# Transformer layer with mixer branches and expert-choice mixture-of-experts feed-forward

A Trainium2 kernel in Tile, and a series of changes to it. Each change is traced through the code, then its result is given.

Mixer branches (`MemUnit`, `GqaUnit`, `NaUnit`) run first, and their projection is added to the residual stream and normalised into `X1`. A router then picks 64 tokens for each of 16 experts: `rounds` finds the largest affinities, `cut` is the threshold, and matmuls of the masks `msk` with `tri_t` and `ones_h` accumulate slot numbers in the PSUM tile `cnp`. For each pair of experts, one-hot matmuls gather the tokens into `XS`, `gate_up` and `down` run against weights taken from `ring`, and `combine` scatters the products back into the residual accumulators before the last normalisation. The framework derives the waits between engines from the reads and writes of each tile, and a tag's `bufs` limits how many of its tiles are alive. The body runs under `tc.manual_schedule()`.

## The inputs

The reference program's inputs, by name, type and shape:

~~~text
x: float32 [1, 512, 1024]
mem: float32 [1, 256, 1024]
w_in: float32 [1, 1024, 5888]
b_gate: float32 [1, 3072]
na_rpb: float32 [1, 8, 15, 31]
gqa_q_gain: float32 [1, 64]
gqa_k_gain: float32 [1, 64]
w_mem_kv: float32 [1, 1024, 1024]
w_branch: float32 [1, 3, 512, 1024]
w_out: float32 [1, 1024, 1024]
ln1_g: float32 [1, 1024]
ln1_b: float32 [1, 1024]
w_router: float32 [1, 1024, 16]
w_gate_up: float32 [1, 16, 1024, 2048]
w_down: float32 [1, 16, 1024, 1024]
ln2_g: float32 [1, 1024]
ln2_b: float32 [1, 1024]
~~~

## The kernel

This version passes the check below. Parts that the changes do not touch are left out, as marked.

~~~python
import math
from contextlib import ExitStack
import concourse.bass as bass
import concourse.tile as tile
from concourse import mybir
from concourse.masks import make_identity
from concourse._compat import with_exitstack
F32 = mybir.dt.float32
F32R = mybir.dt.float32r
F16 = mybir.dt.float16
I32 = mybir.dt.int32
AF = mybir.ActivationFunctionType
ALU = mybir.AluOpType
AX = mybir.AxisListType
PSUM = bass.MemoryType.PSUM
P = 128
D = 1024
S = 512
KD = 8
NT = 4
NEXP = 16
CAP = 64
DN_ALPHA = 2.0 ** 0.25
LN_EPS = 1e-5
RMS_EPS = 1e-6
NEG = -1e30
RSQRT_SEED = float(0x5F3759DF)
N_UNITS = 74
RING = ("E0", "A2", "A3", "A0", "A1", "B0", "B1", "A8", "P", "PT", "A4", "raw", "VS", "A5", "A6", "G0a", "G0b", "G1a", "lo", "X",
        "A7", "G1b", "N", "bf")
ONCE = ("G1a", "G1b", "lo")
LEAVE = {"N": 10, "bf": 10}
PAIRED = {"X": ("hi3", "lo2"), "N": ("hm", "hiB")}
STAY = ("Ma", "Mb", "hi", "t", "tmp", "oh", "lo", "G1a", "G1b")
QUADS = (("E0", "A2", "A3", "A0"), ("A1", "B0", "B1", "A8"), ("P", "PT", "A4", "raw"), ("VS", "A5", "A6", "G0a"), ("G0b", "X", "A7"),
         ("N", "bf"))
PAIRS = tuple(q[i:i + 2] for q in QUADS for i in range(0, len(q) - 1, 2))
PLACES = sum(QUADS[1:5] + QUADS[:1] + QUADS[5:], ())
LAST_ROWS = "bf"
OWN_ROWS = "N"
N_SINGLE = 49
N_PAIR = N_SINGLE + len(RING) - len(ONCE)
WIDTHS = ((0, 1), (N_SINGLE, 2), (N_PAIR, 4), (112, 2), (181, 1))
N_EARLY = 12
HOMES = {30: "E0", 31: "A5", 32: "A6", 33: "bf", N_UNITS - 1: "A7"}
X_SCALE = 1024.0
A_SCALE = 16384.0
# ... lines 48 to 82 left out
def layer_kernel(ctx: ExitStack, tc: tile.TileContext, xt, xn, first0, wu, bgate, rpb, gains, wrt,
# ... lines 84 to 86 left out
    def dump(name, ap):
        if name in dbg:
            nc.sync.dma_start(dbg[name], ap)
    cp = ctx.enter_context(tc.tile_pool(name="cp", bufs=1))
    sp = ctx.enter_context(tc.tile_pool(name="sp", bufs=4, side="right"))
    rp = ctx.enter_context(tc.tile_pool(name="rp", bufs=1))
    mixers, ends, pools = ExitStack(), ExitStack(), {}
    mp = mixers.enter_context(tc.tile_pool(name="mp", bufs=1, reuse_waits="tile"))
    ps = ctx.enter_context(tc.tile_pool(name="ps", bufs=1, space=PSUM))
    ctx.enter_context(tc.manual_schedule())
    def R(tag, shape, name, dt=F32, bufs=None):
        return pools.get(tag, rp if tag in STAY else mp).tile(shape, dt, name=name, tag=tag, bufs=bufs)
# ... lines 99 to 101 left out
    PS_BUFS = {"mm": 3, "S0": 1, "S1": 1, "T0": 1, "T1": 1, "Y": 1}
    class Halves:
        def __init__(self, a, b):
            self.t = (a, b)
# ... lines 106 to 113 left out
    def RH(tag, name, dt=F32R):
        return Halves(*(R(tag + c, [P, 4, S], name + c, dt) for c in "ab"))
    turn = {"S": 0, "T": 0}
    def PB(tag, name, shape=(P, 512), ix=None):
        if tag in turn:
            if ix is None:
                ix = turn[tag]
                turn[tag] = 1 - ix
            tag += str(ix)
        return ps.tile(list(shape), F32, name=name, tag=tag, bufs=PS_BUFS[tag])
    def small(shape, name, dt=F32, bufs=2):
        return sp.tile(shape, dt, name=name, tag=name, bufs=bufs)
    def hi_lo(hi, lo, src):
        nc.scalar.copy(hi, src)
        nc.vector.tensor_tensor(lo, src, hi.bitcast(F32), op=ALU.subtract)
# ... lines 129 to 135 left out
    def rsqrt_pool(y, v):
        nc.gpsimd.tensor_tensor(y, v, minus_half[:, :y.shape[-1]], op=ALU.pow)
# ... lines 138 to 144 left out
    def hi_tile(i):
        return R(("hi", "hiB", "hi3")[i % 3], [P, 1024], f"whi{i}", F32R)
    class Stream:
        AHEAD_DMA = 2
# ... lines 149 to 181 left out
        def prefetch(self, n=2):
            while self.ns < min(N_UNITS, self.used + n):
                self._split()
            while self.nd < min(N_UNITS, self.ns + self.AHEAD_DMA):
                self._dma()
# ... lines 187 to 192 left out
    def lo_tile(i):
        if i % 3 == 2:
            return R("lo2", [P, 1024], f"wlo{i}", F32R)
        return twin("lo", F32R)
# ... lines 197 to 201 left out
    def first_part(t, k, o, n):
        return t[k // 4][:, (k % 4) // 2, o + (k % 2) * n:o + (k % 2) * n + n]
    class Mem:
        def __init__(self, t):
            self.t = t
        def __getitem__(self, ix):
            r = first_part(self.t, ix[1], 0, 256)
            return r[:, ix[2]] if len(ix) > 2 else r
# ... lines 210 to 213 left out
    def load_x(c):
        nc.sync.dma_start(xr[c // 2][:, 2 * (c % 2):2 * (c % 2) + 2], xt[:, 2 * c:2 * c + 2])
# ... lines 216 to 227 left out
    def split_x(c):
        hi_lo(xh[:, 2 * c:2 * c + 2], xl[:, 2 * c:2 * c + 2], xr[c // 2][:, 2 * (c % 2):2 * (c % 2) + 2])
    ident = cp.tile([P, P], F32, name="ident")
# ... lines 231 to 246 left out
    table = cp.tile([P, CAP + 48], F32, name="iota_t")
# ... lines 248 to 250 left out
    lnT = cp.tile([P, 5, KD], F32, name="lnT")
    nc.sync.dma_start(lnT[:, :2], lnt)
    gT = cp.tile([P, KD], F32, name="gT")
    nc.gpsimd.tensor_scalar(gT, lnT[:, 0], 1.0 / X_SCALE, None, op0=ALU.mult)
    def t_piece(acc, whi, wlo, rh, rl, nk):
        for k in range(nk):
            w_h, w_l = whi(k), wlo(k)
            nc.tensor.matmul(acc, w_h, rh[:, k], start=(k == 0), stop=False)
            nc.tensor.matmul(acc, w_h, rl[:, k], start=False, stop=False)
            nc.tensor.matmul(acc, w_l, rh[:, k], start=False, stop=(k == nk - 1))
    def t_unit(acc, u, rh, rl):
        h = u[0].rearrange("p (k c) -> p k c", k=KD)
        lo = u[1].rearrange("p (k c) -> p k c", k=KD)
        t_piece(acc, lambda k: h[:, k], lambda k: lo[:, k], rh, rl, KD)
# ... lines 265 to 284 left out
    ST = {}
# ... lines 286 to 330 left out
    def then(*fs):
        return lambda: [f() for f in fs]
    def rope_stages(q, zs, nh, which):
# ... lines 334 to 341 left out
        def s1():
            nc.scalar.activation(sq, z, AF.Square)
        def s2():
            nc.vector.tensor_reduce(ss, sq, axis=AX.X, op=ALU.add)
            nc.vector.tensor_scalar(ss, ss, 1.0 / 64.0, RMS_EPS, op0=ALU.mult, op1=ALU.add)
            rsqrt(rs, ss, sh, sa)
        def s3():
            nc.vector.tensor_tensor(z, z, rs[:, :, None].to_broadcast([P, n, 64]), op=ALU.mult)
            nc.vector.tensor_tensor(z, z, gain_t[:, which, None, :].to_broadcast([P, n, 64]), op=ALU.mult)
        def s4(part):
            z2 = zs.rearrange("p m (h i two) -> p m h i two", i=32, two=2)
            u2 = sqf[:, :n * 64].rearrange("p (m h i two) -> p m h i two", m=NT, i=32, two=2)
# ... lines 354 to 441 left out
    def proj_piece(u, jj, yh, yl, nm):
# ... lines 443 to 446 left out
        return acc
    def g_branch(g, first, pre=None):
        if first:
            ST["macc"] = RH("M", "macc", F32)
# ... lines 451 to 506 left out
    def recip_norm(pt, sm, heads):
        rc = small([P, 2], "rc")
        nc.vector.reciprocal(rc, sm)
        for h in range(2):
            nc.vector.tensor_scalar(heads(h), heads(h), rc[:, h:h + 1], None, op0=ALU.mult)
    class MemUnit:
        GROUP = 1
        def __init__(self, hp, m):
            self.hp, self.m = hp, m
# ... lines 516 to 532 left out
        def norm(self):
            recip_norm(self.p, self.sm, lambda h: self.p[:, h])
        def T(self):
            self.t = PB("T", f"mt{self.hp}{self.m}", (P, 4, P))
            for i in range(4):
                nc.tensor.transpose(self.t[:, i], self.p[:, i // 2, (i % 2) * P:(i % 2 + 1) * P], ident)
        def tev(self):
            self.pt = twin("PT")[:, :512].rearrange("p (k c) -> p k c", k=4)
            nc.vector.tensor_copy(self.pt, self.t)
# ... lines 542 to 548 left out
        def yev(self, _):
            yh, yl = ST["y2"]
            d = (slice(None), slice(2 * self.hp, 2 * self.hp + 2), slice(self.m * P, (self.m + 1) * P))
            hi_lo(yh[d], yl[d], self.y)
    class GqaUnit:
        GROUP = 2
        def __init__(self, hp, m):
            self.hp, self.m = hp, m
# ... lines 557 to 574 left out
        def norm(self):
            recip_norm(self.p, self.sm, lambda h: self.p[:, h])
# ... lines 577 to 583 left out
        def tev(self):
            self.pt = twin("PT").rearrange("p (h k c) -> p h k c", h=2, k=4)
            nc.vector.tensor_copy(self.pt[:, 0], self.t[0])
            nc.scalar.copy(self.pt[:, 1], self.t[1])
# ... lines 588 to 618 left out
    class NaUnit:
        BLK = (0, 1, 3, 4)
        GROUP = 2
        def __init__(self, hp, cp2):
            self.hp, self.cp2 = hp, cp2
            self.id = f"{hp}{cp2}"
# ... lines 625 to 657 left out
        def tev(self):
            self.pt = twin("PT").rearrange("p (h k c) -> p h k c", h=2, k=4)
            nc.vector.tensor_copy(self.pt[:, 0], self.t[0])
            nc.scalar.copy(self.pt[:, 1], self.t[1])
        def PV(self, group):
            self.y = PB("Y", f"ny{self.id}", (P, 4, P))
            for u in group:
                u.products(self.y[:, 2 * (u.cp2 - self.cp2):])
# ... lines 666 to 683 left out
        def __init__(self):
            self.units = []
            self.last = None
            self.ready = []
        def add(self, us):
            self.units += us
# ... lines 690 to 717 left out
        def drain(self):
            while self.step():
                pass
# ... lines 721 to 730 left out
    class Ring:
# ... lines 732 to 743 left out
        def group(self, groups, limit):
            self.limit = limit
            self.pairs = {t: (f"W{PAIRS.index(g[:2])}", 2048 * len(g), 2048 * j) for g in groups for j, t in enumerate(g)}
            for t in PLACES:
                tag, size, at = self.pairs.get(t, (t, 2048, 0))
                if t == "N" and groups is QUADS:
                    pools[tag] = ends.enter_context(tc.tile_pool(name="lp", bufs=1, reuse_waits="tile"))
# ... lines 751 to 783 left out
        def upto(self, n):
            while self.loads and self.n < n and self.free.issuperset(self.loads[0][1]) and self.n < self.limit:
                self.load()
        def more(self, limit):
            self.upto(min(limit, self.n + 1))
        def get(self, *key):
            return self.t.pop(key)
        def done(self, *key):
            tag = self.tag.pop(key)
            if tag not in ONCE and not (tag in LEAVE and self.order.index(key) >= self.leave[tag]):
                self.free.add(tag)
            self.upto(len(self.order))
# ... lines 796 to 824 left out
    aff, pos = (cp.tile([P, NT, NEXP], F32, name=n) for n in ("aff", "pos"))
# ... lines 826 to 830 left out
    id32 = cp.tile([64, 32], F32R, name="id32")
    lnhl = cp.tile([64, P], F32R, name="lnhl")
    def ln_split():
        for i in (0, 32):
            nc.scalar.copy(id32[i:i + 32], ident[i:i + 32, i:i + 32])
        hi_lo(lnhl[0:32], lnhl[32:64], lnr)
# ... lines 837 to 848 left out
    def router_scale():
        nc.vector.tensor_reduce(fold, ident.rearrange("p (j e) -> p e j", e=32)[:, :NEXP], axis=AX.X, op=ALU.add)
        for i, w in enumerate((wg_t, wb_t)):
            nc.vector.tensor_tensor(w, wr_t, lnT[:, i, :, None].to_broadcast([P, KD, NEXP]), op=ALU.mult)
            nc.vector.tensor_reduce(wsum[:, i], w.rearrange("p k e -> p e k"), axis=AX.X, op=ALU.add)
    def router_sums():
        wps.append(PB("mm", "wps")[:, :2 * NEXP])
        nc.tensor.matmul(wps[0], ones_f, wsum.rearrange("p a e -> p (a e)"), start=True, stop=True)
    def router_centre():
        nc.vector.tensor_copy(rb, wps[0][:, NEXP:])
        nc.vector.scalar_tensor_tensor(wg_g[:, :, :NEXP], wps[0][:, None, :NEXP].to_broadcast([P, KD, NEXP]), -1.0 / D, wg_t,
                                       op0=ALU.mult, op1=ALU.add)
# ... lines 861 to 885 left out
    def load_x1(h):
        X1.append(R("M" + "ab"[h], [P, 2, D], f"x1{h}"))
        nc.sync.dma_start(X1[h], xn[:, 2 * h:2 * h + 2])
    def x1(m):
        return X1[m // 2][:, m % 2]
# ... lines 891 to 897 left out
    XT, LG = {}, {}
# ... lines 899 to 911 left out
    def r_groups(m, k0):
        gp = PB("mm", f"lgt{m}{k0}")[:, :P]
        for j in range(4):
            nc.tensor.matmul(gp[32 * j:32 * j + 32], wg_g[:, k0 + j], XT.pop((m, k0 + j)), start=True, stop=True)
        nc.scalar.copy(lgT[m, k0], gp)
    def r_fold(m):
        LG[m] = PB("mm", f"lg{m}")
        for k0 in (0, 4):
            nc.tensor.matmul(LG[m][:, :NEXP], lgT[m, k0], fold, start=(k0 == 0), stop=(k0 == 4))
# ... lines 921 to 926 left out
    def wo_evac(m, acc, c0, n, q):
        x = x1(m)[:, c0:c0 + n]
        nc.vector.scalar_tensor_tensor(x, x, 2.0 * DN_ALPHA, acc[:, :n], op0=ALU.mult, op1=ALU.add)
        nc.vector.bn_stats(st_all[:, m, q], x)
    def row_scale(ms, nq):
        c = slice(ms[0], ms[-1] + 1)
        for m in ms:
# ... lines 934 to 937 left out
        yield
    def affinity(ms):
        ex = {m: LG[m][:, NEXP:2 * NEXP] for m in ms}
        for m in ms:
# ... lines 942 to 959 left out
    nb_t, r13 = rt[:, 21, :NT], rt[:, 21, 8:8 + NT]
    def norm_cols(ms):
        c = slice(ms[0], ms[-1] + 1)
        nc.gpsimd.tensor_scalar(r13[:, c], rs_y[:, c], X_SCALE, None, op0=ALU.mult)
        for m in ms:
            nc.gpsimd.tensor_scalar(nb_t[:, m:m + 1], mvs[:, m, 0:1], r13[:, m:m + 1], -1.0, op0=ALU.mult, op1=ALU.mult)
    def parts(mp):
        t = X1[mp].bitcast(F16)
        return t[:, :, :D], t[:, :, D:]
    def part(i, m):
        return parts(m // 2)[i][:, m % 2]
    normed = {}
    COLS = [slice(h * 512, h * 512 + 512) for h in range(2)]
    def x1_norm(m):
        scaled = dict(bias=nb_t[:, m:m + 1], scale=r13[:, m:m + 1])
        if m == NT - 1:
            normed[m] = n = [R("tmp", [P, 512], f"xn{m}{h}", bufs=2) for h in range(2)]
            for t, c in zip(n, COLS):
                nc.scalar.activation(t, x1(m)[:, c], AF.Identity, **scaled)
            for t, c in zip(n, COLS):
                nc.scalar.copy(part(0, m)[:, c], t)
        else:
            whole = R("hm" if m < 2 else "hiB", [P, D], f"xn{m}")
            normed[m] = [whole[:, c] for c in COLS]
            nc.scalar.activation(whole, x1(m), AF.Identity, **scaled)
            nc.scalar.copy(part(0, m), whole)
    def x1_low(m):
        for t, c in zip(normed.pop(m), COLS):
            nc.gpsimd.tensor_tensor(part(1, m)[:, c], t, part(0, m)[:, c], op=ALU.subtract)
    def wo_part(acc, m, u, kp, c, n, hooks={}):
        h, lo = (x.rearrange("p (k c) -> p k c", k=2) for x in u)
        for k in range(2):
            kk = 2 * kp + k
            hooks.get(kk, lambda: None)()
            nc.tensor.matmul(acc, mhl[m][:, 0, kk], h[:, k, c:c + n], start=(kk == 0), stop=False)
            nc.tensor.matmul(acc, mhl[m][:, 0, kk], lo[:, k, c:c + n], start=False, stop=False)
            nc.tensor.matmul(acc, mhl[m][:, 1, kk], h[:, k, c:c + n], start=False, stop=(kk == KD - 1))
    accs = [PB(("mm", "mm", "mm", "Y")[m], f"wo{m}") for m in range(NT)]
    for kp in range(4):
        u, = ws.take()
# ... lines 1000 to 1013 left out
    def w_rest(m, c, n, q, hooks={}):
        acc = PB("S", f"woc{m}{c}")
        for kp in range(4):
            wo_part(acc[:, :n], m, us[kp], kp, c, n, hooks)
        wo_evac(m, acc, 512 + c, n, q)
    def rounds(src, lead, dst, back):
        for r in range(8):
            win = src[:, lead - 8 * (r + 1) if lead else 0:]
            b = 56 - 8 * r if back else 8 * r
            t = fresh[:, b:b + 8] if back and r == 0 else dst[:, b:b + 8]
            old = fresh[:, 56:] if lead and r == 0 else win
            nc.vector.max(out=t, in_=old)
            yield
# ... lines 1027 to 1029 left out
    def steps(*gens):
        for g in gens:
            next(g, None)
    def all_of(g):
        for _ in g:
            pass
    def keep_warm(n, bank="T"):
        warm2 = PB(bank, "warm2")
        for _ in range(n):
            nc.tensor.matmul(warm2[:, :P], ident, ident, start=True, stop=True)
    w_rest(0, 0, 512, 1, {2: lambda: r_transpose(3, 0), 5: then(lambda: r_groups(2, 0), lambda: r_groups(3, 0))})
    w_rest(1, 0, 512, 1, {2: lambda: r_transpose(0, 4)})
    all_of(row_scale((0, 1), 2))
    norm_cols((0, 1))
    fresh = PB("Y", "fresh")[:48, :192]
    nc.scalar.copy(fresh, a23)
    w_rest(2, 0, 512, 1, {1: lambda: r_transpose(1, 4), 3: then(lambda: r_groups(0, 4), lambda: r_groups(1, 4)),
                          4: then(lambda: r_fold(0), lambda: r_fold(1), lambda: all_of(affinity((0, 1))), lambda: x1_norm(0), lambda: x1_low(0)),
                          7: then(lambda: r_back(0), lambda: r_back(1))})
    seg = rounds(a01, 0, a23[:, 0:64], True)
    all_of(row_scale((2,), 2))
    norm_cols((2,))
    steps(*[seg] * 6)
    w_rest(3, 0, 256, 1, {2: lambda: r_transpose(2, 4), 6: then(lambda: r_groups(2, 4), lambda: x1_norm(1))})
    f2 = affinity((2,))
    def third():
        r_fold(2)
        steps(f2, seg, seg, f2, seg, seg, seg)
    w_rest(3, 256, 256, 2, {1: third, 4: lambda: r_transpose(3, 4, 2)})
    r_rest(3, 4, 2)
    r_transpose(3, 6, 2)
    r_back(2)
    r_rest(3, 6, 2)
    keep_warm(5)
    all_of(row_scale((3,), 3))
    steps(seg)
    f3 = affinity((3,))
    steps(f3, seg, f3)
    r_back(3)
    all_of(seg)
    norm_cols((3,))
    rl = R("t", [P, 6, NT * NEXP], "rl")
    msk = rl[:, 0].bitcast(F16).rearrange("p (m a e) -> p m a e", m=NT, a=2)
    ones_h = rl[:, 1].bitcast(F16)
    cnt = rl[:, 2:4].rearrange("p a (m e) -> p m a e", m=NT)
    nc.gpsimd.memset(ones_h, 1.0)
    zero_h = rl[:, 2].bitcast(F16)
    nc.gpsimd.memset(zero_h, 0.0)
    x1_low(1)
    for m in (2, 3):
        x1_norm(m)
        x1_low(m)
    aff3 = cp.tile([P, NT, NEXP, 3], F16, name="aff3")
    def split_aff():
        both = rl[:, 4:6].rearrange("p a (m e) -> p a m e", m=NT)
        a, b = both[:, 0], both[:, 1]
        nc.gpsimd.tensor_scalar(a, aff, A_SCALE, None, op0=ALU.mult)
        nc.scalar.copy(aff3[:, :, :, 0], a)
        nc.gpsimd.tensor_tensor(b, a, aff3[:, :, :, 0], op=ALU.subtract)
        nc.scalar.copy(aff3[:, :, :, 1], b)
        nc.gpsimd.tensor_tensor(aff3[:, :, :, 2], b, aff3[:, :, :, 1], op=ALU.subtract)
    keep_warm(29)
    mixers.close()
    singles = ExitStack()
    mp = singles.enter_context(tc.tile_pool(name="np", bufs=1, reuse_waits="tile"))
    for t in PLACES:
        R(t, [P, 2048], f"next{t}")
    ring.whole = True
    ring.upto(len(RING))
    dump("aff", aff)
    all_of(rounds(a23, 64, top, False))
    rev = PB("S", "rev")[:NEXP, :64]
    nc.scalar.copy(rev, top[32:48, ::-1])
    nc.vector.scalar_tensor_tensor(rev, rev, 1.0, top[:NEXP], op0=ALU.mult, op1=ALU.max)
    cut = small([NEXP, 1], "cut", bufs=1)
    nc.vector.tensor_reduce(cut, rev, axis=AX.X, op=ALU.min)
    thp = PB("S", "thp")
    nc.tensor.matmul(thp[:, :NEXP], cut.to_broadcast([NEXP, P]), ident[:NEXP, :NEXP], start=True, stop=True)
    cnp = PB("S", "cnp", (P, NT, 2, NEXP))
    nc.tensor.matmul(cnp.rearrange("p m a e -> p (m a e)"), ones_h, zero_h, start=True, stop=False)
    keep_warm(2)
    thb = thp[:, None, :NEXP].to_broadcast([P, NT, NEXP])
    nc.vector.tensor_tensor(msk[:, :, 0], aff, thb, op=ALU.is_gt)
    nc.vector.tensor_tensor(msk[:, :, 1], aff, thb, op=ALU.is_equal)
    for k in range(NT):
        nc.tensor.matmul(cnp[:, :, 1], ones_h, msk[:, k, 0][:, None, :].to_broadcast([P, NT, NEXP]), start=False, stop=False)
    def count(a, b, block, last=False):
        nc.tensor.matmul(a.rearrange("p m a e -> p (m a e)"), tri_t[:, block], b.rearrange("p m a e -> p (m a e)"),
                         start=False, stop=last)
    for d in range(1, NT):
        count(cnp[:, d:], msk[:, :NT - d], 1)
        count(cnp[:, :NT - d], msk[:, d:], 2)
    count(cnp, msk, 0, True)
    keep_warm(3)
    def positions(e):
        nc.vector.tensor_tensor(cnt[:, :, :, e], cnp[:, :, :, e], msk[:, :, :, e], op=ALU.mult)
        nc.vector.tensor_tensor(pos[:, :, e], cnt[:, :, 0, e], cnt[:, :, 1, e], op=ALU.add)
    positions(slice(0, 2))
    split_aff()
    id16 = cp.tile([P, P], F16, name="id16")
    nc.scalar.copy(id16, ident)
    dump("pos", pos)
    OH, XS, GW = {}, {}, {}
    E = NEXP - 1
    late = small([P, 64], "rp16", bufs=1)
    late_used = [0]
    def late_small(n, dt=F32):
        at_ = late_used[0]
        late_used[0] += n
        assert late_used[0] <= 64
        t = late[:, at_:at_ + n]
        return t if dt == F32 else t.bitcast(dt)
    def onehot(pr):
        if pr == E // 2:
            last = R(LAST_ROWS, [P, 2, KD, P], "xslast")
            XS[pr] = last[:, 0]
            OH[pr] = oh = last[:, 1, :NT // 2].rearrange("p a b -> p (a b)").bitcast(F16).rearrange("p (m s) -> p m s", m=NT)
        else:
            OH[pr] = oh = R("oh", [P, NT, P], f"oh{pr}", F16)
        for m in range(NT):
            nc.vector.tensor_tensor(oh[:, m].rearrange("p (e s) -> p e s", e=2),
                                    iota_t[:, None, :CAP].to_broadcast([P, 2, CAP]),
                                    pos[:, m, 2 * pr:2 * pr + 2, None].to_broadcast([P, 2, CAP]), op=ALU.is_equal)
    SIDES = (slice(0, 64), slice(64, 128))
    def first_onehot(i):
        for m in range(NT):
            nc.vector.tensor_tensor(OH[0][:, m, SIDES[i]], iota_t, pos[:, m, i:i + 1].to_broadcast([P, CAP]), op=ALU.is_equal)
    def first_gather(i, f):
        g = PB("mm", f"ga0{f}{i}")[:, :CAP]
        for m in range(NT):
            for a in range(2):
                for r in SIDES:
                    nc.tensor.matmul(g[r], part(a, m)[:, f * P + r.start:f * P + r.stop], OH[0][:, m, SIDES[i]],
                                     start=(a == 0 and m == 0), stop=(a == 1 and m == NT - 1))
        xs = XS[0][:, f, SIDES[i]]
        if f % 2:
            nc.scalar.activation(xs, g, AF.Identity, bias=lnT[:, 1, f:f + 1], scale=gT[:, f:f + 1])
        else:
            nc.vector.tensor_scalar(xs, g, gT[:, f:f + 1], lnT[:, 1, f:f + 1], op0=ALU.mult, op1=ALU.add)
    def gather_block(pr, f):
        oh = OH[pr]
        if pr not in XS:
            XS[pr] = R("hi", [P, KD, P], f"xs{pr}")
        xs = XS[pr]
        g = PB({3: "S", 4: "T"}.get(f, "mm"), f"ga{pr}{f}", ix=int(pr == 0))[:, :P]
        for m in range(NT):
            for i in range(2):
                for r in SIDES if pr == 0 else (slice(0, P),):
                    nc.tensor.matmul(g[r], part(i, m)[:, f * P + r.start:f * P + r.stop], oh[:, m],
                                     start=(i == 0 and m == 0), stop=(i == 1 and m == NT - 1))
        if f % 2:
            nc.scalar.activation(xs[:, f], g, AF.Identity, bias=lnT[:, 1, f:f + 1], scale=gT[:, f:f + 1])
        else:
            nc.vector.tensor_scalar(xs[:, f], g, gT[:, f:f + 1], lnT[:, 1, f:f + 1], op0=ALU.mult, op1=ALU.add)
    def gather_gates(pr):
        oh = OH[pr]
        GW[pr] = gw = small([P, 2], "gw", bufs=2)
        gp = PB("Y", f"gw{pr}")[:, :6]
        for m in range(NT):
            for r in SIDES if pr == 0 else (slice(0, P),):
                nc.tensor.matmul(gp[r], oh[:, m, r], aff3[:, m, 2 * pr:2 * pr + 2].rearrange("p e a -> p (e a)"),
                                 start=(m == 0), stop=(m == NT - 1))
        for j in range(2):
            for b in (0, 64):
                nc.vector.tensor_reduce(gw[b:b + 64, j:j + 1], gp[j * 64:j * 64 + 64, 3 * j:3 * j + 3], axis=AX.X, op=ALU.add)
        nc.vector.tensor_scalar(gw, gw, 0.5 / A_SCALE, None, op0=ALU.mult)
    def gather(pr):
        for f in range(KD):
            gather_block(pr, f)
        gather_gates(pr)
    GU, HT, YP = {}, {}, {}
    def gate_up(e, ks):
        pr, i = divmod(e, 2)
        if ks[0] == 0:
            GU[e] = tuple(PB(t, f"{n}{e}", ix=0 if e == NEXP - 1 and t == "S" else e % 2) for t, n in (("S", "g"), ("T", "u")))
        def half(k, w, b):
            xs = XS[pr][:, k, i * CAP:(i + 1) * CAP]
            for hf in range(2):
                nc.tensor.matmul(GU[e][b][hf * 64:hf * 64 + 64], xs, w[b][:, hf * 512:hf * 512 + 512],
                                 start=(k == 0), stop=(k == KD - 1))
        if e == NEXP - 1 and len(ks) > 1:
            ws_ = [ring.get("gu", e, k) for k in ks]
            for b in range(2):
                for k, w in zip(ks, ws_):
                    half(k, w, b)
            for k in ks:
                ring.done("gu", e, k)
            return
        for k in ks:
            w = ring.get("gu", e, k)
            for b in (1, 0) if (e, k) == (NEXP - 1, 0) else (0, 1):
                half(k, w, b)
            ring.done("gu", e, k)
    def act_h(e):
        g, u = GU.pop(e)
        HT[e] = th = R("t", [P, 512], f"h{e}")
        nc.scalar.activation(th, g, AF.Tanh, scale=0.5)
        nc.vector.scalar_tensor_tensor(th, th, 1.0, g, op0=ALU.add, op1=ALU.mult)
        for c in (slice(0, 256), slice(256, 512)) if e == NEXP - 1 else (slice(0, 512),):
            nc.vector.scalar_tensor_tensor(th[:, c], th[:, c], GW[e // 2][:, e % 2:e % 2 + 1], u[:, c], op0=ALU.mult,
                                           op1=ALU.mult)
    def h_transpose(e):
        h = HT[e]
        tp = PB("mm", f"ht{e}", (P, 4, P))
        for c in range(4):
            nc.tensor.transpose(tp[:, c], h[:, c * P:(c + 1) * P], ident)
        t = R("tmp", [P, 4, P], f"hT{e}", bufs=2)
        HT[e] = t
        nc.vector.tensor_copy(t, tp)
    def half_transpose(h, t, i):
        tp = PB("mm", f"htl{i}", (P, 4, P))
        for c in range(2 * i, 2 * i + 2):
            nc.tensor.transpose(tp[:, c], h[:, c * P:(c + 1) * P], ident)
        nc.scalar.copy(t[:, 2 * i:2 * i + 2], tp[:, 2 * i:2 * i + 2])
    def products(e, ys, first, hooks={}):
        hT = HT.pop(e)
        for k in range(4):
            w = ring.get("dn", e, k)
            for j in range(2):
                hooks.get((k, j), lambda: None)()
                hf, c = divmod(2 * k + j, 4)
                for o in range(2):
                    nc.tensor.matmul(ys[o][o * 64:o * 64 + 64], hT[:, c, hf * 64:hf * 64 + 64],
                                     w[j][:, o * 512:(o + 1) * 512],
                                     start=(first and k == 0 and j == 0), stop=(k == 3 and j == 1))
            ring.done("dn", e, k)
    def down(e, hooks={}):
# ... lines 1257 to 1267 left out
    GT = {}
    def slots_T(pr, other):
        gp = PB("S", f"gT{pr}", (P, NT, P), ix=other)
        for m in range(NT):
            nc.tensor.matmul(gp[:, m], OH[pr][:, m], id16, start=True, stop=True)
        g = R("tmp", [P, NT, P], f"GT{pr}", F32R, bufs=2)
        GT[pr] = g
        nc.scalar.copy(g, gp)
    ACC = {}
    def acc_of(m):
        if m // 2 not in ACC:
            ACC[m // 2] = R("G1a" if m < 2 else "G1b", [P, 2, D], f"acc{m // 2}")
        return ACC[m // 2][:, m % 2]
    def ln_row(row, h, nm, bank="mm", ix=None):
        bc = PB(bank, nm, ix=ix)
        for j in range(4):
            r = 8 * row + 4 * h + j
            nc.tensor.matmul(bc[:, j * P:(j + 1) * P], id32[:, r:r + 1].to_broadcast([64, P]), lnhl, start=True, stop=True)
        return bc
    class Residual:
        def __init__(self):
            self.row = {}
        def rows(self, i, banks=(("mm", None), ("mm", None))):
            for h, (bank, ix) in enumerate(banks):
                self.row[i, h] = ln_row(i, h, f"r1{i}{h}", bank, ix)[:, None, :].to_broadcast([P, 2, 512])
        def part(self, mp, h):
            acc_of(2 * mp)
            return ACC[mp][:, :, h * 512:(h + 1) * 512]
        def add(self, h):
            c = slice(h * 512, (h + 1) * 512)
            for mp in range(2):
                hi, lo = parts(mp)
                nc.vector.tensor_tensor(self.part(mp, h), hi[:, :, c], lo[:, :, c], op=ALU.add)
        def scale(self, h):
            for mp in range(2):
                a = self.part(mp, h)
                nc.vector.scalar_tensor_tensor(a, a, DN_ALPHA / X_SCALE, self.row[0, h], op0=ALU.mult, op1=ALU.mult)
        def shift(self, h):
            for mp in range(2):
                a = self.part(mp, h)
                nc.vector.scalar_tensor_tensor(a, self.row[1, h], DN_ALPHA, a, op0=ALU.mult, op1=ALU.add)
        def finish(self):
            self.rows(0, (("S", 1), ("T", 1)))
            self.rows(1)
            for f in (self.scale, self.shift):
                f(0)
                f(1)
    def combine(pr, other, banks={3: "S", 4: "T"}):
        yh, yl = YP.pop(pr)
        g = GT.pop(pr)
        for i in range(2 * NT):
            m, o = divmod(i, 2)
            c = slice(o * 512, (o + 1) * 512)
            tag = banks.get(i, "mm")
            cb = PB(tag, f"cb{pr}{m}{o}", ix=other if tag in turn else None)
            nc.tensor.matmul(cb, g[:, m], yh[:, c], start=True, stop=False)
# ... lines 1324 to 1326 left out
    HALVES = [(slice(o * 64, o * 64 + 64), slice(o * 512, o * 512 + 512)) for o in range(2)]
# ... lines 1328 to 1356 left out
    def last_own():
        own, half, base = OH[E // 2][:, :, CAP:], ST["half"], ST["base"]
        nc.vector.tensor_copy(ST["pick"], own)
        code = late_small(2, F16)
        for m in range(NT):
            nc.vector.tensor_scalar(code[:, m:m + 1], base, 8.0, 2.0 * m - 8.0, op0=ALU.mult, op1=ALU.add)
# ... lines 1363 to 1369 left out
    class Rows:
        def __init__(self):
            self.sums, self.sq = (late_small(2 * NT).rearrange("p (o m) -> p o m", o=2) for _ in range(2))
            self.nm, self.v, self.y = (late_small(NT) for _ in range(3))
        def slots(self):
            gp = PB("T", "gTe", (P, NT, P), ix=0)
            own = OH[E // 2][:, :, :CAP]
            for m in range(NT):
                for r, _ in HALVES:
                    nc.tensor.matmul(gp[r, m], own[:, m], id16, start=True, stop=True)
            nc.scalar.copy(self.g, gp)
        def match(self):
            oh, prev = OH[E // 2], OH[E // 2 - 1]
            self.mp = mp = PB("mm", "same")[:, :2 * CAP]
            for m in range(NT):
                nc.tensor.matmul(mp[:, CAP:], prev[:, m], oh[:, m, CAP:], start=(m == 0), stop=False)
        def match_own(self):
            oh, mp = OH[E // 2], self.mp
            own = R(OWN_ROWS, [P, 2 * D], "GTe", F32R)
            self.g = own[:, :NT * P].rearrange("p (m s) -> p m s", m=NT)
            self.same, self.same6 = (own[:, NT * P + i * 3 * CAP:NT * P + (i + 1) * 3 * CAP] for i in range(2))
            for r, _ in HALVES:
                for m in range(NT):
                    nc.tensor.matmul(mp[r, :CAP], oh[:, m, :CAP], oh[:, m, CAP:], start=False, stop=(m == NT - 1))
            self.spread_match(self.same, mp[:, :CAP])
            self.spread_match(self.same6, mp[:, CAP:])
        def spread_match(self, t, mp):
            nc.scalar.copy(t[:, CAP:2 * CAP], mp)
            for i in (0, 2):
                nc.gpsimd.tensor_scalar(t[:, i * CAP:(i + 1) * CAP], iota_t, 0.0, None, op0=ALU.mult)
        def add_match(self, t, ys):
            for y in ys:
                for o, (_, c) in enumerate(HALVES):
                    nc.tensor.matmul(ST["fin"], t[:, (1 - o) * CAP:(3 - o) * CAP], y[:, c], start=False, stop=False)
        def down(self):
            ys = PB("Y", f"y{E - 1}a"), PB("T", f"y{E - 1}b", ix=0)
# ... lines 1406 to 1409 left out
        def combine(self, m):
            for o, (_, c) in enumerate(HALVES):
                cb = PB("T" if m % 2 and o else "mm", f"cbe{m}{o}", ix=0)
                nc.tensor.matmul(cb, self.g[:, m], self.yy[:, c], start=True, stop=True)
                a = acc_of(m)[:, c]
                nc.vector.scalar_tensor_tensor(a, a, 1.0, cb, op0=ALU.mult, op1=ALU.add, accum_out=self.sums[:, o, m:m + 1])
            nm = self.nm[:, m:m + 1]
            nc.vector.tensor_scalar(nm, self.sums[:, 0, m:m + 1], self.sums[:, 1, m:m + 1], -1.0 / D, op0=ALU.add, op1=ALU.mult)
            for o, (_, c) in enumerate(HALVES):
                nc.scalar.activation(ST["junk"], acc_of(m)[:, c], AF.Square, bias=nm, accum_out=self.sq[:, o, m:m + 1])
        def take(self, m):
            for r, c in HALVES:
                nc.tensor.matmul(ST["fin"][r], ST["pick"][:, m], acc_of(m)[:, c], start=(m == 0), stop=False)
        def centre(self, m):
            x = acc_of(m)
            nc.vector.scalar_tensor_tensor(x, x, self.nm[:, m:m + 1], ST["g2"], op0=ALU.add, op1=ALU.mult)
        def spread(self):
            nc.vector.tensor_tensor(self.v, self.sq[:, 0], self.sq[:, 1], op=ALU.add)
            nc.vector.tensor_scalar(self.v, self.v, 1.0 / D, LN_EPS, op0=ALU.mult, op1=ALU.add)
            rsqrt_pool(self.y, self.v)
        def finish(self, m):
            x = acc_of(m)
            nc.vector.scalar_tensor_tensor(x, x, self.y[:, m:m + 1], ST["b2"], op0=ALU.mult, op1=ALU.add)
            nc.sync.dma_start(out[:, m], x)
    def last_rows(h, hT):
        fin = ST["fin"]
        t, d = PB("T", "lastst", ix=0)[:, :2], PB("Y", "lastd")[:, :1]
        nc.tensor.matmul(t, ST["pair"], ST["eps2"], start=True, stop=False)
        products(E, (fin, fin), False, {(0, 1): lambda: half_transpose(h, hT, 1)})
        st, mv = late_small(6), late_small(2)
        v, y = (late_small(1) for _ in range(2))
        x = R("t", [P, 512], "lastx")
        nc.vector.bn_stats(st, fin)
        nc.vector.bn_aggr(mv, st)
        nc.tensor.matmul(d, ST["diff"], mv[:, 0:1], start=True, stop=True)
        nc.tensor.matmul(t, ST["pair"], mv, start=False, stop=True)
        nc.vector.tensor_scalar(v, d, d, t[:, 1:2], op0=ALU.mult, op1=ALU.add)
        rsqrt_pool(y, v)
        nc.vector.scalar_tensor_tensor(x, fin, t[:, 0:1], ST["gB"], op0=ALU.subtract, op1=ALU.mult)
        nc.vector.scalar_tensor_tensor(x, x, y, ST["bB"], op0=ALU.mult, op1=ALU.add)
        nc.gpsimd.indirect_dma_start(out.rearrange("p m (h n) -> (p m h) n", h=2),
                                     bass.IndirectOffsetOnAxis(ap=ST["rowat"], axis=0), x, None,
                                     bounds_check=2 * S - 1, oob_is_err=False)
    OH[0] = R("oh", [P, NT, P], "oh0", F16)
    XS[0] = R("hi", [P, KD, P], "xs0")
    first_onehot(0)
    first_gather(0, 0)
    first_gather(0, 1)
    first_onehot(1)
    positions(slice(2, NEXP))
    own = iter(())
    res = Residual()
    rows = Rows()
    for e in range(NEXP):
        if e == 0:
            for k in range(KD):
                gate_up(0, (k,))
                if k < KD - 2:
                    gather_block(0, k + 2)
                else:
                    first_gather(1, k - KD + 2)
            gather_gates(0)
        elif e < NEXP - 2:
            odd = e % 2
            for k in range(4):
                if k == 3:
                    h_transpose(e - 1)
                    if odd:
                        if e > 1:
                            combine((e - 3) // 2, 1 - odd)
                        slots_T(e // 2, 1 - odd)
                    if e == 12:
                        table_rows(1)
                        steps(own)
                    if e == 13:
                        rows.match()
                        rows.match_own()
                        rows.slots()
                gate_up(e, (k,))
                if e == 2 and 0 < k < 3:
                    res.add(k - 1)
                if e == 12 and k == 0:
                    last_tables()
                    own = last_own()
                    steps(own)
            if odd and e < NEXP - 3:
                onehot(e // 2 + 1)
            if e == NEXP - 5:
                ends.close()
                lp = ctx.enter_context(tc.tile_pool(name="lq", bufs=1, reuse_waits="tile"))
                pools.update({OWN_ROWS: lp, LAST_ROWS: lp})
                for t in (OWN_ROWS, LAST_ROWS):
                    R(t, [P, 2048], f"home{t}")
                onehot(E // 2)
            down(e - 1, {(2, 0): res.finish} if e == 2 else {})
            if e == 4:
                wide.close()
                mp = ctx.enter_context(tc.tile_pool(name="qp", bufs=1, reuse_waits="tile"))
                ring.group(QUADS, len(ring.order))
            for k in range(4, KD):
                if (e, k) == (2, 6):
                    singles.close()
                    wide = ExitStack()
                    mp = wide.enter_context(tc.tile_pool(name="wp", bufs=1, reuse_waits="tile"))
                    ring.group(PAIRS, N_PAIR)
                gate_up(e, (k,))
        elif e == NEXP - 2:
            gate_up(e, (0,))
            ST["fin"] = PB("S", "fin", ix=1)
            rows.take(0)
            gate_up(e, (1,))
            h_transpose(e - 1)
            rows.take(1)
            gate_up(e, (2,))
            down(e - 1)
            rows.take(2)
            gate_up(e, (3,))
            rows.take(3)
            gate_up(e, (4,))
            ys = YP[e // 2 - 1]
            combine(e // 2 - 1, 1, {3: "Y", 4: "T"})
            gate_up(e, (5, 6, 7))
        else:
            gate_up(e, (0,))
            h_transpose(e - 1)
            rows.add_match(rows.same6, ys)
            rows.down()
            gate_up(e, (1,))
            for m in (0, 2):
                rows.combine(m)
                rows.combine(m + 1)
                gate_up(e, (m + 2,))
                rows.centre(m)
                gate_up(e, (m + 3,))
                rows.centre(m + 1)
            gate_up(e, (6, 7))
        act_h(e)
        if e % 2 and e < NEXP - 3:
            gather(e // 2 + 1)
            if e == NEXP - 5:
                gather(E // 2)
                table_rows(0)
    rows.add_match(rows.same, (rows.yy,))
    keep_warm(1, "mm")
    h_last, HT[E] = HT[E], R("tmp", [P, 4, P], f"hT{E}", bufs=2)
    hT_last = HT[E]
    half_transpose(h_last, hT_last, 0)
    keep_warm(1, "mm")
    rows.spread()
    for m in range(NT):
        rows.finish(m)
    last_rows(h_last, hT_last)
def _perm(a):
    return a.reshape(8, 8, 8, -1).swapaxes(0, 1).reshape(512, -1)
def _down_slots(w):
    import numpy as np
    return w.reshape(NEXP, 4, 2, 128, 1024).swapaxes(2, 3).reshape(NEXP, 4, 128, 2048)
def _expert_stream(gu, dn):
    import numpy as np
    unit = {"gu": lambda e, k: gu[e, k * 128:(k + 1) * 128], "dn": lambda e, k: dn[e, k]}
    order = expert_order()
    blocks = []
# ... lines 1572 to 1583 left out
    def tu(w, c):
        return w[:, c:c + 128].reshape(8, 128, 128).swapaxes(0, 1).reshape(128, 1024)
    def nu(w, c, h):
        return w[h * 512:(h + 1) * 512, c:c + 256].reshape(4, 128, 256).swapaxes(0, 1).reshape(128, 1024)
    def wide(w, c, kp):
        return w[kp * 256:(kp + 1) * 256, c:c + 512].reshape(2, 128, 512).swapaxes(0, 1).reshape(128, 1024)
    def pu(g, jp):
        return w_br[g][:, jp * 256:(jp + 1) * 256].reshape(4, 128, 256).swapaxes(0, 1).reshape(128, 1024)
# ... lines 1592 to 1647 left out
_ORDER = ("xt", "xn", "first0", "wu", "bgate", "rpb", "gains", "wrt", "lnp", "lnt", "wst", "csn", "nmask", "tri", "iota")
def kernel(**inputs):
# ... lines 1650 to 1655 left out
    for name in _ORDER:
        a = np.ascontiguousarray(prep[name])
        arrays[f"in_{name}"] = a
        args.append(nc.dram_tensor(f"in_{name}", a.shape, mybir.dt.from_np(a.dtype), kind="ExternalInput").ap())
    args.append(nc.dram_tensor("out_0", (128, 4, 1024), F32, kind="ExternalOutput").ap())
# ... lines 1661 to 1666 left out
~~~

## The check

Each version is built for the chip and then run in the instruction-level simulator with its race detector on. The run must end, and the outputs must be finite and agree with the reference within bounds. A version can fail by a data race (a PSUM bank conflict among them), a semaphore race, a deadlock, NaN or inf, wrong values, a read of memory that it has not written, or a refusal by the build. The simulator fills memory that was never written with NaN and refuses most reads of bytes that still belong to an earlier tile. Tile gives a tile its slot at its first write; tiles of one tag take their slots in the order in which the code first writes them, while other ready work may be reordered; a deadlock over slots is found when the kernel is built.

## Change 1, to the kernel above

~~~diff
--- before.py
+++ after.py
@@ -1119,7 +1119,9 @@
     for d in range(1, NT):
         count(cnp[:, d:], msk[:, :NT - d], 1)
         count(cnp[:, :NT - d], msk[:, d:], 2)
-    count(cnp, msk, 0, True)
+    for k in range(NT):
+        nc.tensor.matmul(cnp[:, :, 1], ones_h, msk[:, k, 0][:, None, :].to_broadcast([P, NT, NEXP]), start=False,
+                         stop=(k == NT - 1))
     keep_warm(3)
     def positions(e):
         nc.vector.tensor_tensor(cnt[:, :, :, e], cnp[:, :, :, e], msk[:, :, :, e], op=ALU.mult)
~~~

The change replaces the last `count(cnp, msk, 0, True)` with a second loop of `ones_h` matmuls over `msk[:, k, 0]` into `cnp[:, :, 1]`, the last of which carries the stop flag. Two things are to be checked: whether `cnp` receives the `tri_t` block 0 term for both halves of `msk`, and whether `cnp[:, :, 1]` counts each `msk[:, k, 0]` exactly once.

`count` multiplies a mask by `tri_t[:, block]`. In `for d in range(1, NT)`, block 1 carries `msk[:, :NT - d]` into `cnp[:, d:]` and block 2 carries `msk[:, d:]` into `cnp[:, :NT - d]`. With `d` from 1 to 3, each of the four tiles receives from the other three only. The line taken out joined tile m of `msk` to tile m of `cnp`, in both halves. Without it the block 0 term is absent: a token's number leaves out the chosen tokens of its own tile, and of 64 chosen at least 16 share some tile.

The first `ones_h` loop, still in place, adds `msk[:, k, 0]` to `cnp[:, :, 1]` for `k` from 0 to 3. The added loop does the same four matmuls with `start=False`, so they accumulate. If n tokens pass `is_gt`, the half for `is_equal` starts at 2n instead of n.

`positions` copies both errors into `pos`, and the one-hot compare with `iota_t` then places tokens in slots that are not their ranks. With distinct affinities n is 63, so the token at the threshold starts at 126, past the 64 slots, and drops out of the gather and the combine.

Verdict: it gives wrong values.

Result: the version gave wrong values.

~~~text
output 0 (1, 512, 1024): relative error 8.191e-01 (under 2e-2 is asked for); farthest at (0, 296, 373): -2.399388313293457 for 3.0613667964935303
~~~

## Change 2, to the kernel above

~~~diff
--- before.py
+++ after.py
@@ -1073,8 +1073,6 @@
     ones_h = rl[:, 1].bitcast(F16)
     cnt = rl[:, 2:4].rearrange("p a (m e) -> p m a e", m=NT)
     nc.gpsimd.memset(ones_h, 1.0)
-    zero_h = rl[:, 2].bitcast(F16)
-    nc.gpsimd.memset(zero_h, 0.0)
     x1_low(1)
     for m in (2, 3):
         x1_norm(m)
@@ -1105,21 +1103,21 @@
     nc.vector.tensor_reduce(cut, rev, axis=AX.X, op=ALU.min)
     thp = PB("S", "thp")
     nc.tensor.matmul(thp[:, :NEXP], cut.to_broadcast([NEXP, P]), ident[:NEXP, :NEXP], start=True, stop=True)
-    cnp = PB("S", "cnp", (P, NT, 2, NEXP))
-    nc.tensor.matmul(cnp.rearrange("p m a e -> p (m a e)"), ones_h, zero_h, start=True, stop=False)
     keep_warm(2)
     thb = thp[:, None, :NEXP].to_broadcast([P, NT, NEXP])
     nc.vector.tensor_tensor(msk[:, :, 0], aff, thb, op=ALU.is_gt)
     nc.vector.tensor_tensor(msk[:, :, 1], aff, thb, op=ALU.is_equal)
-    for k in range(NT):
-        nc.tensor.matmul(cnp[:, :, 1], ones_h, msk[:, k, 0][:, None, :].to_broadcast([P, NT, NEXP]), start=False, stop=False)
-    def count(a, b, block, last=False):
+    cnp = PB("S", "cnp", (P, NT, 2, NEXP))
+    def count(a, b, block, first=False):
         nc.tensor.matmul(a.rearrange("p m a e -> p (m a e)"), tri_t[:, block], b.rearrange("p m a e -> p (m a e)"),
-                         start=False, stop=last)
+                         start=first, stop=False)
+    count(cnp, msk, 0, True)
     for d in range(1, NT):
         count(cnp[:, d:], msk[:, :NT - d], 1)
         count(cnp[:, :NT - d], msk[:, d:], 2)
-    count(cnp, msk, 0, True)
+    for k in range(NT):
+        nc.tensor.matmul(cnp[:, :, 1], ones_h, msk[:, k, 0][:, None, :].to_broadcast([P, NT, NEXP]), start=False,
+                         stop=(k == NT - 1))
     keep_warm(3)
     def positions(e):
         nc.vector.tensor_tensor(cnt[:, :, :, e], cnp[:, :, :, e], msk[:, :, :, e], op=ALU.mult)
@@ -1151,21 +1149,6 @@
                                     iota_t[:, None, :CAP].to_broadcast([P, 2, CAP]),
                                     pos[:, m, 2 * pr:2 * pr + 2, None].to_broadcast([P, 2, CAP]), op=ALU.is_equal)
     SIDES = (slice(0, 64), slice(64, 128))
-    def first_onehot(i):
-        for m in range(NT):
-            nc.vector.tensor_tensor(OH[0][:, m, SIDES[i]], iota_t, pos[:, m, i:i + 1].to_broadcast([P, CAP]), op=ALU.is_equal)
-    def first_gather(i, f):
-        g = PB("mm", f"ga0{f}{i}")[:, :CAP]
-        for m in range(NT):
-            for a in range(2):
-                for r in SIDES:
-                    nc.tensor.matmul(g[r], part(a, m)[:, f * P + r.start:f * P + r.stop], OH[0][:, m, SIDES[i]],
-                                     start=(a == 0 and m == 0), stop=(a == 1 and m == NT - 1))
-        xs = XS[0][:, f, SIDES[i]]
-        if f % 2:
-            nc.scalar.activation(xs, g, AF.Identity, bias=lnT[:, 1, f:f + 1], scale=gT[:, f:f + 1])
-        else:
-            nc.vector.tensor_scalar(xs, g, gT[:, f:f + 1], lnT[:, 1, f:f + 1], op0=ALU.mult, op1=ALU.add)
     def gather_block(pr, f):
         oh = OH[pr]
         if pr not in XS:
@@ -1450,13 +1433,10 @@
         nc.gpsimd.indirect_dma_start(out.rearrange("p m (h n) -> (p m h) n", h=2),
                                      bass.IndirectOffsetOnAxis(ap=ST["rowat"], axis=0), x, None,
                                      bounds_check=2 * S - 1, oob_is_err=False)
-    OH[0] = R("oh", [P, NT, P], "oh0", F16)
-    XS[0] = R("hi", [P, KD, P], "xs0")
-    first_onehot(0)
-    first_gather(0, 0)
-    first_gather(0, 1)
-    first_onehot(1)
+    onehot(0)
+    gather_block(0, 0)
     positions(slice(2, NEXP))
+    gather_block(0, 1)
     own = iter(())
     res = Residual()
     rows = Rows()
@@ -1466,9 +1446,8 @@
                 gate_up(0, (k,))
                 if k < KD - 2:
                     gather_block(0, k + 2)
-                else:
-                    first_gather(1, k - KD + 2)
-            gather_gates(0)
+                elif k == KD - 2:
+                    gather_gates(0)
         elif e < NEXP - 2:
             odd = e % 2
             for k in range(4):
~~~

The change drops `zero_h`, starts `cnp` with the block 0 `count`, ends it with the `ones_h` loop, and builds pair 0 with `onehot(0)` and whole `gather_block` calls. Two things are to be checked: whether the start matmul covers every element of `cnp` that later matmuls add to, and whether each `XS[0][:, k]` is written before `gate_up` reads it.

`cnp` has NT·2·NEXP = 128 fp32 columns on 128 partitions. `count(cnp, msk, 0, True)` now passes `start=first` and writes all 128 columns, after the `is_gt` and `is_equal` lines have filled both halves of `msk`. The matmuls for `d` = 1 to 3 and the four on `cnp[:, :, 1]` address subsets of those columns with `start=False`. The Trainium skill's page "PSUM — Partial Sum Buffer" states that such a matmul adds wherever an earlier one set the bit. Each term enters once, and the fourth `ones_h` matmul carries the stop, on the second half alone; the same page finds that this flag has no observable effect.

`onehot(0)` fills both 64-column sides of `OH[0]` from `pos[:, m, 0:2]`, which `positions(slice(0, 2))` wrote. `gather_block(0, 0)` and `gather_block(0, 1)` are issued before the loop. Inside it, `gather_block(0, k + 2)` follows `gate_up(0, (k,))` for `k` up to 5, so block k always precedes its reader, and all 128 columns of it are written for expert 1 too.

Blocks 3 and 4 use `S1` and `T1`, while `GU[0]` holds `S0` and `T0`. `gather_gates(0)` precedes `act_h(0)`.

Verdict: it passes the check.

Result: the version passed the check.

## Change 3, on top of change 2

~~~diff
--- before.py
+++ after.py
@@ -1073,6 +1073,8 @@
     ones_h = rl[:, 1].bitcast(F16)
     cnt = rl[:, 2:4].rearrange("p a (m e) -> p m a e", m=NT)
     nc.gpsimd.memset(ones_h, 1.0)
+    zero_h = rl[:, 2].bitcast(F16)
+    nc.gpsimd.memset(zero_h, 0.0)
     x1_low(1)
     for m in (2, 3):
         x1_norm(m)
@@ -1103,21 +1105,21 @@
     nc.vector.tensor_reduce(cut, rev, axis=AX.X, op=ALU.min)
     thp = PB("S", "thp")
     nc.tensor.matmul(thp[:, :NEXP], cut.to_broadcast([NEXP, P]), ident[:NEXP, :NEXP], start=True, stop=True)
+    cnp = PB("S", "cnp", (P, NT, 2, NEXP))
+    nc.tensor.matmul(cnp.rearrange("p m a e -> p (m a e)"), ones_h, zero_h, start=True, stop=False)
     keep_warm(2)
     thb = thp[:, None, :NEXP].to_broadcast([P, NT, NEXP])
     nc.vector.tensor_tensor(msk[:, :, 0], aff, thb, op=ALU.is_gt)
     nc.vector.tensor_tensor(msk[:, :, 1], aff, thb, op=ALU.is_equal)
-    cnp = PB("S", "cnp", (P, NT, 2, NEXP))
-    def count(a, b, block, first=False):
+    for k in range(NT):
+        nc.tensor.matmul(cnp[:, :, 1], ones_h, msk[:, k, 0][:, None, :].to_broadcast([P, NT, NEXP]), start=False, stop=False)
+    def count(a, b, block, last=False):
         nc.tensor.matmul(a.rearrange("p m a e -> p (m a e)"), tri_t[:, block], b.rearrange("p m a e -> p (m a e)"),
-                         start=first, stop=False)
-    count(cnp, msk, 0, True)
+                         start=False, stop=last)
     for d in range(1, NT):
         count(cnp[:, d:], msk[:, :NT - d], 1)
         count(cnp[:, :NT - d], msk[:, d:], 2)
-    for k in range(NT):
-        nc.tensor.matmul(cnp[:, :, 1], ones_h, msk[:, k, 0][:, None, :].to_broadcast([P, NT, NEXP]), start=False,
-                         stop=(k == NT - 1))
+    count(cnp, msk, 0, True)
     keep_warm(3)
     def positions(e):
         nc.vector.tensor_tensor(cnt[:, :, :, e], cnp[:, :, :, e], msk[:, :, :, e], op=ALU.mult)
@@ -1149,6 +1151,17 @@
                                     iota_t[:, None, :CAP].to_broadcast([P, 2, CAP]),
                                     pos[:, m, 2 * pr:2 * pr + 2, None].to_broadcast([P, 2, CAP]), op=ALU.is_equal)
     SIDES = (slice(0, 64), slice(64, 128))
+    def first_onehot(i, ms):
+        for m in ms:
+            nc.vector.tensor_tensor(OH[0][:, m, SIDES[i]], iota_t, pos[:, m, i:i + 1].to_broadcast([P, CAP]), op=ALU.is_equal)
+    def first_gather(i):
+        g = PB("mm", f"ga00{i}")[:, :CAP]
+        for m in range(NT):
+            for a in range(2):
+                for r in SIDES:
+                    nc.tensor.matmul(g[r], part(a, m)[:, r], OH[0][:, m, SIDES[i]], start=(a == 0 and m == 0),
+                                     stop=(a == 1 and m == NT - 1))
+        return g
     def gather_block(pr, f):
         oh = OH[pr]
         if pr not in XS:
@@ -1181,7 +1194,7 @@
             gather_block(pr, f)
         gather_gates(pr)
     GU, HT, YP = {}, {}, {}
-    def gate_up(e, ks):
+    def gate_up(e, ks, hook=lambda: None):
         pr, i = divmod(e, 2)
         if ks[0] == 0:
             GU[e] = tuple(PB(t, f"{n}{e}", ix=0 if e == NEXP - 1 and t == "S" else e % 2) for t, n in (("S", "g"), ("T", "u")))
@@ -1200,7 +1213,9 @@
             return
         for k in ks:
             w = ring.get("gu", e, k)
-            for b in (1, 0) if (e, k) == (NEXP - 1, 0) else (0, 1):
+            for n, b in enumerate((1, 0) if (e, k) == (NEXP - 1, 0) else (0, 1)):
+                if n:
+                    hook()
                 half(k, w, b)
             ring.done("gu", e, k)
     def act_h(e):
@@ -1433,21 +1448,27 @@
         nc.gpsimd.indirect_dma_start(out.rearrange("p m (h n) -> (p m h) n", h=2),
                                      bass.IndirectOffsetOnAxis(ap=ST["rowat"], axis=0), x, None,
                                      bounds_check=2 * S - 1, oob_is_err=False)
-    onehot(0)
-    gather_block(0, 0)
+    OH[0] = R("oh", [P, NT, P], "oh0", F16)
+    XS[0] = R("hi", [P, KD, P], "xs0")
+    first_onehot(0, range(NT))
+    g = first_gather(0)
+    first_onehot(1, (0, 1))
+    nc.vector.tensor_scalar(XS[0][:, 0, :CAP], g, gT[:, 0:1], lnT[:, 1, 0:1], op0=ALU.mult, op1=ALU.add)
+    first_onehot(1, (2, 3))
     positions(slice(2, NEXP))
-    gather_block(0, 1)
     own = iter(())
     res = Residual()
     rows = Rows()
     for e in range(NEXP):
         if e == 0:
             for k in range(KD):
-                gate_up(0, (k,))
+                gate_up(0, (k,), (lambda: gather_block(0, 1)) if k == 0 else lambda: None)
                 if k < KD - 2:
                     gather_block(0, k + 2)
                 elif k == KD - 2:
                     gather_gates(0)
+                    g = first_gather(1)
+                    nc.scalar.activation(XS[0][:, 0, CAP:], g, AF.Identity, bias=lnT[:, 1, 0:1], scale=gT[:, 0:1])
         elif e < NEXP - 2:
             odd = e % 2
             for k in range(4):
~~~

The change restores the `zero_h` start of `cnp`, gathers block 0 of pair 0 in two halves, and issues `gather_block(0, 1)` through a hook inside `gate_up`. Two things are to be checked: whether `XS[0][:, 0, CAP:]` is written before expert 1's `gate_up` reads it, and whether `XS[0][:, 1]` is written before `gate_up(0, (1,))` reads it.

`first_onehot(1, (0, 1))` and `first_onehot(1, (2, 3))` complete the second side of `OH[0]` before the loop. At `k == KD - 2`, `first_gather(1)` multiplies that side with feature block 0, and the activation stores it in `XS[0][:, 0, CAP:]`. Expert 0 has `i` = 0 and takes columns 0 to 63, which the `tensor_scalar` wrote before the loop. Columns 64 to 127 are first wanted by `gate_up(1, (0,))`, issued an expert later, and the framework makes that read wait for the activation. The inner loop counts in `n`, so `i` stays `e % 2`.

For `k == 0` the hook is `gather_block(0, 1)`. It runs when `n` is 1, between the two `half` calls, and its activation writes all of `XS[0][:, 1]`. `gate_up(0, (1,))` comes after it in the code and waits for it. Blocks 2 to 7 follow two iterations ahead of their readers.

The hooked gather starts its group in an `mm` bank, while the two groups of `GU[0]`, of which only the gate's is open by then, are in `S0` and `T0`; a start clears bits in its own bank only.

Verdict: it passes the check.

Result: the version passed the check.
